# A change to a kernel

A Trainium2 kernel in raw Bass. Each change is traced through the code before it is run; then its result is given, and at the end why.

## The inputs

From the reference program:

~~~python
D_MODEL = 1024
BATCH = 1
SEQ = 1024
DEPTH = 1
DEC_BATCH = 1
DEC_SEQ = 32
PAST_LEN = 128
CHUNK = 64
HEAD_DIM = 64
CONV_DIM = 256
CONV_K = 3
FOX_HEADS = 8
FOX_DIM = FOX_HEADS * HEAD_DIM
MEM_HEADS = 4
MEM_DIM = MEM_HEADS * HEAD_DIM
N_MEM = 256
MIX_DIM = CONV_DIM + FOX_DIM + MEM_DIM
IN_COLS = 3 * CONV_DIM + 3 * FOX_DIM + FOX_HEADS + MEM_DIM
D_FF = 2816
Q_BLOCK = 128
EPS = 1e-6
F32 = jnp.float32
kernel_name = 'hybrid_streaming_conv_fox_memory_step'
_drawn_inputs = setup_inputs
def setup_inputs(seed: int = 0) -> dict:
    key = jax.random.key(seed)
    ks = jax.random.split(key, 32)
    def nrm(k, shape, scale=1.0):
        return jax.random.normal(k, shape, F32) * scale
    def gain(k, n):
        return 1.0 + 0.02 * jax.random.normal(k, (DEPTH, n), F32)
    return {
        'x_prompt': nrm(ks[0], (BATCH, SEQ, D_MODEL)),
        'x_sample': nrm(ks[1], (DEC_BATCH, DEC_SEQ, D_MODEL)),
        'cache_fox_k': nrm(ks[2], (DEPTH, DEC_BATCH, PAST_LEN, FOX_HEADS, HEAD_DIM)),
        'cache_fox_v': nrm(ks[3], (DEPTH, DEC_BATCH, PAST_LEN, FOX_HEADS, HEAD_DIM)),
        'cache_fox_logf': jax.nn.log_sigmoid(2.0 + nrm(ks[4], (DEPTH, DEC_BATCH, PAST_LEN, FOX_HEADS), 0.5)),
        'state_conv': nrm(ks[5], (DEPTH, DEC_BATCH, CONV_K - 1, CONV_DIM)),
        'cache_mem_k': nrm(ks[6], (DEPTH, DEC_BATCH, N_MEM, MEM_HEADS, HEAD_DIM)),
        'cache_mem_v': nrm(ks[7], (DEPTH, DEC_BATCH, N_MEM, MEM_HEADS, HEAD_DIM)),
        'mem_prompt': nrm(ks[8], (BATCH, N_MEM, D_MODEL)),
        'norm_ffn1': gain(ks[9], D_MODEL),
        'w_ffn1_gate': nrm(ks[10], (DEPTH, D_MODEL, D_FF), D_MODEL ** -0.5),
        'w_ffn1_up': nrm(ks[11], (DEPTH, D_MODEL, D_FF), D_MODEL ** -0.5),
        'w_ffn1_down': nrm(ks[12], (DEPTH, D_FF, D_MODEL), D_FF ** -0.5),
        'norm_mix': gain(ks[13], D_MODEL),
        'w_in': nrm(ks[14], (DEPTH, D_MODEL, IN_COLS), D_MODEL ** -0.5),
        'b_forget': 2.0 + nrm(ks[15], (DEPTH, FOX_HEADS), 0.5),
        'conv_w': nrm(ks[16], (DEPTH, CONV_K, CONV_DIM), CONV_K ** -0.5),
        'conv_b': nrm(ks[17], (DEPTH, CONV_DIM), 0.02),
        'q_norm_fox': gain(ks[18], HEAD_DIM),
        'k_norm_fox': gain(ks[19], HEAD_DIM),
        'q_norm_mem': gain(ks[20], HEAD_DIM),
        'k_norm_mem': gain(ks[21], HEAD_DIM),
        'norm_mem': gain(ks[22], D_MODEL),
        'w_mem_kv': nrm(ks[23], (DEPTH, D_MODEL, 2 * MEM_DIM), D_MODEL ** -0.5),
        'w_out': nrm(ks[24], (DEPTH, MIX_DIM, D_MODEL), MIX_DIM ** -0.5),
        'norm_ffn2': gain(ks[25], D_MODEL),
        'w_ffn2_gate': nrm(ks[26], (DEPTH, D_MODEL, D_FF), D_MODEL ** -0.5),
        'w_ffn2_up': nrm(ks[27], (DEPTH, D_MODEL, D_FF), D_MODEL ** -0.5),
        'w_ffn2_down': nrm(ks[28], (DEPTH, D_FF, D_MODEL), D_FF ** -0.5),
        'norm_final': gain(ks[29], D_MODEL),
    }
def setup_inputs(seed=0):
    import zlib
    import numpy as np
    out = dict(_drawn_inputs(seed))
    spreads = {}
    factors = {'cache_fox_logf': 33.176,
     'norm_ffn1': 4.687,
     'conv_b': 34.477,
     'q_norm_fox': 48.733,
     'k_norm_fox': 7.917,
     'q_norm_mem': 8.0,
     'k_norm_mem': 11.071,
     'norm_mem': 2.786,
     'norm_ffn2': 7.963,
     'norm_final': 8.569,
     'state_conv': 3.53}
    for name, (base, spread) in spreads.items():
        noise = np.random.default_rng([zlib.crc32(name.encode()), seed]).standard_normal(out[name].shape)
        drawn = base * np.exp(spread * noise) if base else spread * noise
        out[name] = __import__('jax').numpy.asarray(drawn.astype(out[name].dtype))
    for name, factor in factors.items():
        out[name] = (out[name] * factor).astype(out[name].dtype)
    return out
~~~

## The kernel

This version passes the check below. Parts that the changes do not touch are left out, as marked.

~~~python
import concourse.bass as bass
import concourse.mybir as mybir
from concourse.alu_op_type import AluOpType as ALU
from contextlib import ExitStack, nullcontext
F32 = mybir.dt.float32
F32R = mybir.dt.float32r
BF16 = mybir.dt.bfloat16
ACT = mybir.ActivationFunctionType
AX = mybir.AxisListType
P = 128
EPS = 1e-6
MASKED = -1e30
EXP_LN_SET = "natural_log_exp_and_others"
SILU_SET = "silu_and_others"
def hybrid_step(nc, i, o):
    D = i["x_prompt"].shape[2]
    SEQ = i["x_prompt"].shape[1]
    DEC = i["x_sample"].shape[1]
# ... lines 19 to 26 left out
    T = SEQ + DEC
# ... lines 28 to 45 left out
    with ctx:
        def sb(name, shape, dt=F32, scope=ctx):
            return scope.enter_context(nc.sbuf_tensor(name, shape, dt))
        def sem(name):
            return ctx.enter_context(nc.semaphore(name))
        PS = ctx.enter_context(nc.psum_tensor("banks", [P, 8 * 512], F32))
        def bank(b, n, rows=P):
            return PS[0:rows, 512 * b:512 * b + n]
# ... lines 54 to 127 left out
        mixf = sb("mix_f32", [P, T], F32, ms_)
# ... lines 129 to 148 left out
        wfh = sb("wf_hi", [P, KT, P], F32R, cs)
        wfl = sb("wf_lo", [P, KT, P], F32R, cs)
# ... lines 151 to 158 stand in the diff
        Q1 = sb("q_hi_lo", [P, PAIR, T], F32R, xs)
        Q2 = sb("q_hi_and_max", [P, PAIR, T], F32R, xs)
# ... lines 161 to 168 left out
        PRT = sb("probsT", [P, 4, 512], F32, xs)
        junk = sb("scores_minusF", [P, SEQ], F32, xs)
        nF = sb("minusF", [P, PAIR, KEYS], F32, xs)
        memtok1 = sb("mem_by_token", [P, D], F32, xs)
        xs.close()
# ... lines 174 to 187 left out
        memf = [b[:, 0:4 * NMEM].rearrange("p (k n) -> p k n", k=4) for b in (mixf, vT)]
# ... lines 189 to 202 left out
        FFN = semaphores("ffn", "gate_loaded up_loaded gate_sums up_sums gate_hi up_hi gate_lo up_lo gate_sums_lo "
                         "up_sums_lo gate_done up_done gate_m1 up_m1 gate_c up_c silu prod stored forms forms_hi forms_lo "
# ... lines 205 to 207 left out
        NORM = {1: semaphores("norm", "squares sums mean rough dve hi lo")}
        fg = semaphores("forget", "wloaded wsplit proj dve act past turned copied stored")
# ... lines 210 to 216 stand in the diff
        s_xkeep, s_xback = sem("x_kept"), sem("x_back")
        mp = semaphores("memprep", "loaded scaled act dve turned hi lo")
        fin = semaphores("final", "turned dve act gain stored_a stored_b stored_c")
        row_stored = (fin["stored_a"], fin["stored_b"], fin["stored_c"])
        ITER = {"conv": CONV // P, "fox": FOX // P, "mem": MEM // P}
        MIXER = [(k, it) for k in ("conv", "fox", "mem") for it in range(ITER[k])]
        ATTEND = MIXER[ITER["conv"]:ITER["conv"] + ITER["fox"]]
        NG = len(ATTEND)
        MEMV = ITER["conv"] + NG
# ... lines 226 to 238 left out
        PROJ = {"fox": [(x, b, c) for b, x in enumerate("qkv") for c in range(3)]}
        PBANK = {"fox": [0, 1, 2, 3, 4, 5, 0, 1, 7]}
        NORMED = {k: [n for n, u in enumerate(PROJ[k]) if u[0] != "v"] for k in PROJ}
        SUMS_IN = {"fox": {n: n - 1 for n in range(1, 7)}}
# ... lines 243 to 286 left out
        BLOCKS = {k: key_blocks(k) for k in FULL}
        PARTS = {k: [(n, u[0], u[6], DEC if u[4] == SEQ else 512, 512 * (u[4] // 512))
# ... lines 289 to 298 left out
        NPROJ = {k: len(PROJ[k]) for k in PROJ}
        NSQ = {k: len(NORMED[k]) for k in PROJ}
        NRM = {k: nrm_count(k, NSQ[k] - 1) for k in PROJ}
        NV = {"fox": 3}
        NTT = {k: len(TT[k]) for k in TT}
        NB = {k: len(BLOCKS[k]) for k in BLOCKS}
# ... lines 305 to 308 left out
        def half_rows(j):
            return slice(HD * j, HD * j + HD)
# ... lines 311 to 324 left out
        ROWS = [[(PT, j) for j in range(PAIR)]] + [[(t, j), (t + 1, j)] for j in range(PAIR) for t in range(0, PT, 2)]
        MEM_S = [4, 5]
        MEM_OUT = [[1, 2, 6, 2, 1, 6], [2, 1, 6, 0, 7, 6]]
        MB, MR = 12, len(ROWS)
# ... lines 329 to 335 left out
        def mem_block(p, n):
            x, e = divmod(n, 2)
            j, c = divmod(x, 3)
            q0, w = (512 * c, 512) if c < 2 else (SEQ, DEC)
            return x, j, MEM_KV * p + P * e + (NMEM if c == 2 else 0), 4 * p + e + (2 if c == 2 else 0), q0, w, e == 0
        def mem_rows(p, i):
# ... lines 342 to 352 stand in the diff
        CPIECES = [(0, CN, 0, 0), (CN, CN, 0, 1), (2 * CN, SEQ - 2 * CN, 0, 2), (SEQ, DEC, 2, 2)]
        CBANK = [[6, 4, 5, 7, 0, 1, 2, 3, 6], [4, 5, 6, 7, 0, 1, 2, 3, 4]]
# ... lines 355 to 366 left out
        OBANK = [3, 4, 5, 2, 1, 0, 7, 6]
        OLAST = [3, 2, 1, 0]
        def out_bank(c, d):
            return OLAST[d % 4] if c == 2 else OBANK[d]
# ... lines 371 to 387 left out
        def products(n):
            r = []
            for u in range(NU * n, NU * n + NU):
                zs = RUNS[u][2]
                for which in ("gate", "up"):
                    for x, z in enumerate(zs):
                        b0 = 3 * x if len(zs) == 2 or which == "gate" else 3
# ... lines 395 to 449 left out
        def _(sp):
# ... lines 451 to 648 left out
            def store_tokens(g):
# ... lines 650 to 655 left out
                sp.wait_ge(A["tcopied"], upto(NTT, g + 1))
                dst = o["fox_v_prompt"][0, 0].rearrange("(t p) h d -> p t (h d)", p=P)
                for j in range(PAIR):
                    sp.dma_start(dst[:, :, c + HD * j:c + HD * j + HD], VO[:, 0:PT, j, half_rows(j)])\
                      .then_inc(A["stored"], 16)
                    sample = o["fox_v_sample"][0, 0].rearrange("p h d -> p (h d)")
                    sp.dma_start(sample[:, c + HD * j:c + HD * j + HD], VO[0:DEC, PT, j, half_rows(j)])\
                      .then_inc(A["stored"], 16)
            def store_mem_tokens(p):
                c = p * P
                sp.wait_ge(A["tcopied"], mem(p, "tcopied", 1))
                dst = o["mem_k_prompt"][0, 0].rearrange("(t p) h d -> p t (h d)", p=P)
                sp.dma_start(dst[:, :, c:c + P], ktok[:, 2 * p:2 * p + 2, :]).then_inc(A["stored"], 16)
                sp.wait_ge(A["tcopied"], mem(p, "tcopied", 2))
                dst = o["mem_v_prompt"][0, 0].rearrange("(t p) h d -> p t (h d)", p=P)
                for j in range(PAIR):
                    sp.dma_start(dst[:, :, c + HD * j:c + HD * j + HD], VO[:, 4 * p:4 * p + 2, j, half_rows(j)])\
                      .then_inc(A["stored"], 16)
# ... lines 674 to 682 left out
            sp.dma_start(negF_rows, FN[:, :]).then_inc(fg["stored"], 16)
            sp.wait_ge(fg["stored"], 16)
# ... lines 685 to 687 left out
            with nc.allow_non_contiguous_dma(reason="8 columns"):
                sp.dma_start(o["fox_logf_prompt"][0, 0].rearrange("(t p) h -> p t h", p=P), ltok[:, 0:PT, :])\
                  .then_inc(fg["stored"], 16)
                sp.dma_start(o["fox_logf_sample"][0, 0], ltok[0:DEC, PT, :]).then_inc(fg["stored"], 16)
            for t in range(2):
                sp.dma_start(memtok[t], memory[:, t, :]).then_inc(mp["loaded"], 16)
            for g, (kind, it) in enumerate(ATTEND):
# ... lines 695 to 697 left out
                if g + 1 < NG:
                    load_minusF(g + 1)
                    load_cached(g + 1)
# ... lines 701 to 707 stand in the diff
            sp.wait_ge(W["lo"], 3 * len(MIXER))
            sp.wait_ge(A["proj"], mem(1, "proj", 2))
# ... lines 710 to 713 left out
            sp.wait_ge(MIX["stored"], 16 * MEMV)
            for x in range(2):
                sp.dma_start(hl[:, 3 * x:3 * x + 3, :].bitcast(F32), mix_rows[3 * x:3 * x + 3].rearrange("b p n -> p b n"))\
                  .then_inc(MIX[f"loaded{x}"], 16)
# ... lines 718 to 724 stand in the diff
            sp.wait_ge(OUT["lo"], 4)
            load_w_out(7)
            for p in range(2):
                sp.wait_ge(A["pv"], mem(p, "pv", MB))
                sp.wait_ge(A["stored"], mem(p, "stored", 48))
# ... lines 730 to 741 left out
            for n, done in enumerate(row_stored):
                sp.wait_ge(done, 16 * len(range(n, NT, 3)))
            sp.wait_ge(CONVS["stored"], 32 * ITER["conv"])
            sp.wait_ge(fg["stored"], 48)
# ... lines 746 to 852 left out
        def _(act):
# ... lines 854 to 968 left out
            def final_squares(r):
                tiles = FRUNS[r]
                for x, t in enumerate(tiles):
# ... lines 972 to 979 left out
                    act.activation(astg[0:n].rearrange("p a j n -> p (a j n)")[:, 0:D], bank(FBANK[t], D, n), ACT.Square,
                                   scale=float(D) ** -0.5, accum_out=f_cols(r, 0)[0:n, x:x + 1]).then_inc(fin["act"], 1)
# ... lines 982 to 1106 left out
            def conv_step(it):
                L = CONVS
                for p, (s, w, sh, c) in enumerate(CPIECES):
# ... lines 1110 to 1116 left out
                    act.activation(cacc[:, s:s + w], cin[:, s + sh + 2:s + sh + 2 + w], ACT.Identity,
                                   bias=cvw[:, 3, it:it + 1], scale=cvw[:, 2, it:it + 1]).then_inc(L["act"], 1)
# ... lines 1119 to 1122 left out
            def forget_log():
                act.wait_ge(fg["dve"], 4)
                act.activation(fe[:, :], fe[:, :], ACT.Exp, scale=-1.0).then_inc(fg["act"], 1)
                act.wait_ge(fg["act"], 1)
                act.activation(fe[:, :], fe[:, :], ACT.Ln, bias=onec[0:FH, 0:1]).then_inc(fg["act"], 1)
            def w_out_hi(b):
                act.wait_ge(OUT[f"loaded{b % 4}"], 32)
# ... lines 1130 to 1136 stand in the diff
                proj0, sq0, nrm0, tt0, b0 = (upto(n, g) for n in (NPROJ, NSQ, NRM, NTT, NB))
                def head_rough(m):
# ... lines 1139 to 1146 left out
                def k_hi(c):
# ... lines 1148 to 1151 left out
                    for j in range(PAIR):
                        act.activation(KS1[half_rows(j), j, s:s + w], kT[half_rows(j), s:s + w], ACT.Copy)\
                            .then_inc(A["khi"], 1)
                def q_hi(c):
                    s, w = CHUNKS[c]
                    act.wait_ge(A["nrm"], nrm0 + nrm_count(kind, c))
                    for q in (Q1, Q2):
                        for j in range(PAIR):
                            act.activation(q[half_rows(j), j, s:s + w], qT[half_rows(j), s:s + w], ACT.Copy)\
                                .then_inc(A["qhi"], 1)
                def tokens(q):
                    what, t0, nt, b, at = TT[kind][q]
                    act.wait_ge(A["tturned"], tt0 + max(x for x, y in enumerate(TT[kind]) if y[0] == what and y[3] == b) + 1)
                    n = tile_rows(kind, t0)
                    src = PS[0:n, 512 * b + at:512 * b + at + nt * P].rearrange("p (t n) -> p t n", t=nt)
                    if what == "k":
                        act.activation(ktok[0:n, t0:t0 + nt, :], src, ACT.Copy).then_inc(A["tcopied"], 1)
                        return
                    for j in range(PAIR):
                        mm = act.activation(VO[0:n, t0:t0 + nt, j, half_rows(j)], src[:, :, half_rows(j)], ACT.Copy)
                    mm.then_inc(A["tcopied"], 1)
                def maxima(x):
                    act.wait_ge(A["mturned"], 5 * g + x + 1)
                    if x == 0:
                        act.activation(Q2[HD:HD + 1, 0, SEQ:T], PS[HD:HD + 1, 512 * 2:512 * 2 + DEC], ACT.Copy,
                                       scale=-1.0)
                        act.activation(Q2[0:1, 1, SEQ:T], PS[0:1, 512 * 2 + DEC:512 * 2 + 2 * DEC], ACT.Copy,
                                       scale=-1.0).then_inc(A["mcopied"], 1)
# ... lines 1180 to 1182 left out
                    act.activation(Q2[r:r + 1, j, 512 * h:512 * h + 512], PS[r:r + 1, 512 * b:512 * b + 512], ACT.Copy,
                                   scale=-1.0).then_inc(A["mcopied"], 1)
                def exps(n):
                    j, kc, kr, vo, q0, w = BLOCKS[kind][n][0:6]
                    act.wait_ge(A["keyed"], b0 + n + 1)
                    if b0 + n >= 4:
                        act.wait_ge(A["pv"], b0 + n - 3)
                    dst = PRT[0:kr, (b0 + n) % 4, 0:w]
# ... lines 1191 to 1205 stand in the diff
                    act.activation(vT[:, s:s + w], bank(PBANK[kind][n], w), ACT.Copy).then_inc(A["vcopied"], 1)
                if g == 0:
                    forget_log()
                for n, (what, _, c) in enumerate(PROJ[kind]):
# ... lines 1210 to 1231 left out
                    if n == 7:
                        act.wait_ge(A["stored"], upto(NSTORED, g))
                        tokens(0)
                for q in range(1, 5):
                    tokens(q)
                for x in range(3):
# ... lines 1238 to 1244 stand in the diff
                        v_copy(8)
# ... lines 1246 to 1259 stand in the diff
                    if t:
                        act.wait_ge(mp["act"], t)
# ... lines 1262 to 1281 left out
            def mem_past(p):
                act.wait_ge(A["cturned"], mem(p, "cturned", 1))
                act.wait_ge(A["kdve"], 4 * upto(NKP, NG))
                s = MEM_KV * p + NMEM
                act.activation(kT[:, s:s + NMEM], bank(5 if p else 0, NMEM), ACT.Copy).then_inc(A["past"], 1)
            def mem_k_hi(p):
# ... lines 1288 to 1290 left out
                for j in range(PAIR):
                    act.activation(KS1[half_rows(j), j, s:s + w], kT[half_rows(j), s:s + w], ACT.Copy)\
                        .then_inc(A["khi"], 1)
            def mem_q_hi(p, c):
# ... lines 1295 to 1298 left out
                for q in MEM_Q[p]:
                    for j in range(PAIR):
                        act.activation(q[half_rows(j), j, s:s + w], qT[half_rows(j), s:s + w], ACT.Copy)\
                            .then_inc(A["qhi"], 1)
# ... lines 1303 to 1306 left out
            def mem_tokens(p):
                act.wait_ge(A["stored"], upto(NSTORED, NG))
                act.wait_ge(A["tturned"], mem(p, "tturned", 2 if p else 1))
                c = 512 if p else 512 * 3
                act.activation(ktok[:, 2 * p:2 * p + 2, :], PS[:, c:c + 2 * P].rearrange("p (t n) -> p t n", t=2),
                               ACT.Copy).then_inc(A["tcopied"], 1)
                act.wait_ge(A["tturned"], mem(p, "tturned", 2))
                c = 512 + 2 * P if p else 512 * 4
                src = PS[:, c:c + 2 * P].rearrange("p (t n) -> p t n", t=2)
                for j in range(PAIR):
                    mm = act.activation(VO[:, 4 * p:4 * p + 2, j, half_rows(j)], src[:, :, half_rows(j)], ACT.Copy)
                mm.then_inc(A["tcopied"], 1)
            def mem_maxima(p, x):
                Q2p, b = MEM_Q[p][1], 512 * TURN_BANK[p]
                act.wait_ge(A["mturned"], mem(p, "mturned", x + 1))
                if x == 0:
                    act.activation(Q2p[HD:HD + 1, 0, SEQ:T], PS[HD:HD + 1, b:b + DEC], ACT.Copy, scale=-1.0)
                    act.activation(Q2p[0:1, 1, SEQ:T], PS[0:1, b + DEC:b + 2 * DEC], ACT.Copy, scale=-1.0)\
                        .then_inc(A["mcopied"], 1)
# ... lines 1326 to 1328 left out
                act.activation(Q2p[r:r + 1, j, 512 * h:512 * h + 512], PS[r:r + 1, b:b + 512], ACT.Copy, scale=-1.0)\
                    .then_inc(A["mcopied"], 1)
            def mem_exps(p, n):
                w = mem_block(p, n)[5]
                act.wait_ge(A["keyed"], mem(p, "keyed", n + 1))
                if n >= 4:
                    act.wait_ge(A["pv"], mem(p, "pv", n - 3))
                elif p:
                    act.wait_ge(A["pv"], mem(0, "pv", MB - 3 + n))
# ... lines 1338 to 1356 stand in the diff
                mem_rough(0, 0)
                mem_squares(0, 1)
# ... lines 1359 to 1388 left out
                for n in range(MB):
                    mem_exps(0, n)
                    if n == 1:
# ... lines 1392 to 1411 stand in the diff
            for b in range(4, KT - 1):
# ... lines 1413 to 1415 left out
            ffn(1, lambda c: act.wait_ge(OUT["resid"], KT * min(c + 1, 3)),
                lambda: act.wait_ge(OUT["done"], 2 * KT + 5), lambda: None)
# ... lines 1418 to 1420 left out
        def _(dve):
# ... lines 1422 to 1427 left out
            def rstd(sem_, at, ms, r0, r):
                dve.scalar_tensor_tensor(r, ms, EPS, r0, ALU.add, ALU.mult).then_inc(sem_, 1)
                dve.wait_ge(sem_, at + 1)
                dve.scalar_tensor_tensor(r, r, -0.5, r0, ALU.mult, ALU.mult).then_inc(sem_, 1)
                dve.wait_ge(sem_, at + 2)
                dve.scalar_tensor_tensor(r, r, 1.5, r0, ALU.add, ALU.mult).then_inc(sem_, 1)
                dve.wait_ge(sem_, at + 3)
            def chunk_sums(n, c):
                N, w = NORM[n], CHUNKS[c][1]
                dve.wait_ge(N["squares"], c + 1)
                for st, half in enumerate((4, 2)):
                    if st:
                        dve.wait_ge(N["sums"], 3 * c + st)
                    dve.tensor_tensor(nsq[:, 0:half, 0:w], nsq[:, 0:half, 0:w], nsq[:, half:2 * half, 0:w],
                                      ALU.add).then_inc(N["sums"], 1)
# ... lines 1443 to 1445 left out
                dve.tensor_tensor(nsum[:, 0:w], nsq[:, 0, 0:w], nsq[:, 1, 0:w], ALU.add).then_inc(N["sums"], 1)
# ... lines 1447 to 1829 left out
            def attend(g):
                kind, it = ATTEND[g]
                proj0, sq0, nrm0, b0 = (upto(n, g) for n in (NPROJ, NSQ, NRM, NB))
# ... lines 1833 to 1835 left out
                def normed(m):
# ... lines 1837 to 1843 left out
                    for what, c0, p0, pn in pieces(kind, n):
                        b = 512 * PBANK[kind][n] + p0
                        dve.scalar_tensor_tensor(dst[what][:, c0:c0 + pn], PS[:, b:b + pn], gains[what],
                                                 hr[:, p0:p0 + pn], ALU.mult, ALU.mult).then_inc(A["nrm"], 1)
                def k_parts(c):
# ... lines 1849 to 1852 left out
                    for j in range(PAIR):
                        dve.tensor_copy(KS1[half_rows(1 - j), j, s:s + w], kT[half_rows(j), s:s + w])\
                           .then_inc(A["kdve"], 1)
                    for j in range(PAIR):
                        dve.wait_ge(A["khi"], 2 * upto(NKP, g) + 2 * c + j + 1)
                        r = half_rows(j)
                        dve.tensor_tensor(KS2[r, j, s:s + w], kT[r, s:s + w], KS1[r, j, s:s + w].bitcast(F32),
                                          ALU.subtract).then_inc(A["kdve"], 1)
                def q_lo(c):
                    s, w = CHUNKS[c]
                    for j in range(PAIR):
                        dve.wait_ge(A["qhi"], 12 * g + 4 * c + j + 1)
                        r = half_rows(j)
                        dve.tensor_tensor(Q1[half_rows(1 - j), j, s:s + w], qT[r, s:s + w],
                                          Q1[r, j, s:s + w].bitcast(F32), ALU.subtract).then_inc(A["qlo"], 1)
                def smax(n):
# ... lines 1869 to 1873 left out
                    dve.wait_ge(A["scores"], 18 * g + n + 1)
                    if 18 * g + n:
                        dve.wait_ge(A["smax"], 18 * g + n)
                    dve.tensor_tensor_reduce(junk[0:rows, 0:w], PS[0:rows, b:b + w], nF[0:rows, j, k0:k0 + w], 1.0,
                                             -3e38, ALU.add, ALU.max, m).then_inc(A["smax"], 1)
                def mixed(x):
# ... lines 1880 to 1896 stand in the diff
                    normed(m)
                    if g == 0 and m == 1:
# ... lines 1899 to 1909 left out
                for n in range(18):
                    smax(n)
                for x in range(6):
                    mixed(x)
            def memory_scaled():
                dve.wait_ge(mp["act"], 2)
                dve.tensor_scalar(tiny[:, 2:4], tiny[:, 0:2], 1.0 / D, None, ALU.mult).then_inc(mp["dve"], 1)
                dve.wait_ge(mp["act"], 4)
                rstd(mp["dve"], 1, tiny[:, 2:4], tiny[:, 14:16], tiny[:, 12:14])
                for t in range(2):
                    dve.tensor_scalar(memtok[t], memtok[t], tiny[:, 12 + t:13 + t], None, ALU.mult)\
                       .then_inc(mp["scaled"], 1)
            def mem_normed(p, m):
# ... lines 1923 to 1929 left out
                if what == "q":
                    if p:
                        dve.wait_ge(A["qhi"], mem(0, "qhi", 4 * c + 4))
# ... lines 1933 to 1935 left out
                dve.scalar_tensor_tensor(dst, bank(MEM_BANK[p][n], w), gains, hr[:, 0:w], ALU.mult, ALU.mult)\
                   .then_inc(A["nrm"], 1)
            def mem_k_parts(p):
# ... lines 1939 to 1941 left out
                for j in range(PAIR):
                    dve.tensor_copy(KS1[half_rows(1 - j), j, s:s + w], kT[half_rows(j), s:s + w])\
                       .then_inc(A["kdve"], 1)
                for j in range(PAIR):
                    dve.wait_ge(A["khi"], mem(p, "khi", j + 1))
                    r = half_rows(j)
                    dve.tensor_tensor(KS2[r, j, s:s + w], kT[r, s:s + w], KS1[r, j, s:s + w].bitcast(F32),
                                      ALU.subtract).then_inc(A["kdve"], 1)
            def mem_q_lo(p, c):
                s, w = CHUNKS[c]
                q = MEM_Q[p][0]
                for j in range(PAIR):
                    dve.wait_ge(A["qhi"], mem(p, "qhi", 4 * c + j + 1))
                    r = half_rows(j)
                    dve.tensor_tensor(q[half_rows(1 - j), j, s:s + w], qT[r, s:s + w], q[r, j, s:s + w].bitcast(F32),
                                      ALU.subtract).then_inc(A["qlo"], 1)
            def mem_smax(p, first, last):
                for i in range(first, last + 1):
                    rows = TILES[ROWS[i][0][0]][1]
                    b = 512 * mem_rows(p, i)
                    if p and i == 0:
                        dve.wait_ge(A["mturned"], mem(0, "mturned", 5))
                    dve.wait_ge(A["scores"], mem(p, "scores", i + 1))
                    dve.reduce_max(mcol[0:rows, HD + 2 * i:HD + 2 * i + 2],
                                   PS[0:rows, b:b + 2 * NMEM].rearrange("p (a n) -> p a n", a=2), axis=AX.X)\
                       .then_inc(A["smax"], 1)
            def mem_mixed(p, x):
# ... lines 1969 to 1984 stand in the diff
                dve.wait_ge(MIX["stored"], 16 * MEMV)
# ... lines 1986 to 2038 left out
        def _(pe):
# ... lines 2040 to 2080 left out
            def pair_product(n, which, u, s, z, b0, by_block, means):
                f = FFN
                G, D, C = GSLOT if which == "gate" else USLOT, f[f"{which}_done"], f[f"{which}_c"]
# ... lines 2084 to 2228 left out
            def attend(g):
                kind, it = ATTEND[g]
                proj0, sq0, nrm0, tt0, b0 = (upto(n, g) for n in (NPROJ, NSQ, NRM, NTT, NB))
                v = ITER["conv"] + g
                def head_sums(m):
# ... lines 2234 to 2236 left out
                    pe.wait_ge(A["squares"], sq0 + m + 1)
# ... lines 2238 to 2244 stand in the diff
                    pe.wait_ge(A["ck_loaded"], 16 * g + 16)
                    pe.wait_ge(A["nrm"], nrm0 + nrm_count(kind, 0))
                    pe.transpose(PS[:, 0:P], ck[:, 0, :], ident[:, :]).then_inc(A["cturned"], 1)
                def bank_free(n):
                    b = PBANK[kind][n]
                    if b in PBANK[kind][:n]:
                        pe.wait_ge(A["nrm"], nrm0 + nrm_count(kind, PBANK[kind].index(b)))
# ... lines 2252 to 2258 stand in the diff
                            pe.wait_ge(fg["dve"], 5)
                    elif g == 0 and n == 5:
# ... lines 2261 to 2269 left out
                def turn_tokens(q):
                    what, t0, nt, b, at = TT[kind][q]
                    if what == "k":
                        pe.wait_ge(A["nrm"], nrm0 + NRM["fox"])
# ... lines 2274 to 2279 left out
                    mm.then_inc(A["tturned"], 1)
                def scores(n):
# ... lines 2282 to 2285 left out
                    if n == 0:
                        pe.wait_ge(A["nrm"], nrm0 + NRM[kind])
                        pe.wait_ge(A["qhi"], 12 * g + 12)
                        pe.wait_ge(A["qlo"], 6 * g + 6)
# ... lines 2290 to 2293 left out
                    elif n in (2, 3):
                        pe.wait_ge(A["tcopied"], tt0 + n)
                    if unit_after(kind, n):
                        pe.wait_ge(A["smax"], 18 * g + unit_after(kind, n))
# ... lines 2298 to 2314 left out
                def turn_four(j, h):
                    if j:
# ... lines 2317 to 2319 left out
                        else:
                            pe.wait_ge(A["tcopied"], tt0 + NTT[kind])
                    elif h:
                        pe.wait_ge(A["tcopied"], tt0 + 1)
                        if g == 0:
                            pe.wait_ge(fg["copied"], 5)
                    else:
                        pe.wait_ge(A["mcopied"], 5 * g + 1)
                    for t in range(4):
                        mm = turn_max(2 + PT * j + 4 * h + t, (2, 3, 7, 7)[2 * j + h], t * P)
                    mm.then_inc(A["mturned"], 1)
                def keyed(n):
                    j, kc, kr, vo, q0, w, ob, oc, first, last, diag = BLOCKS[kind][n]
                    if n == 0:
                        pe.wait_ge(A["mcopied"], 5 * g + 3)
                        pe.wait_ge(A["kdve"], 4 * upto(NKP, g + 1))
                    elif n == len(FULL[kind]):
                        pe.wait_ge(A["mcopied"], 5 * g + 5)
                    if n >= 3:
                        pe.wait_ge(A["expd"], b0 + n - 2)
# ... lines 2340 to 2345 left out
                    mm.then_inc(A["keyed"], 1)
                def e_of(vo):
                    return 6 <= vo <= PT
                def last_v(steps):
                    s, w = span(kind, 8)
                    for k in steps:
                        if k == 0:
                            pe.wait_ge(A["smax"], 18 * g + 9)
# ... lines 2354 to 2356 left out
                def weigh(n):
                    j, kc, kr, vo, q0, w, ob, oc, first, last, diag = BLOCKS[kind][n]
                    pe.wait_ge(A["expd"], b0 + n + 1)
                    if n == 0:
                        pe.wait_ge(A["tcopied"], tt0 + 5)
                    elif e_of(vo):
                        pe.wait_ge(A["tcopied"], tt0 + 7)
# ... lines 2364 to 2370 stand in the diff
                    s, w = span(kind, n)
                    if n == 8:
# ... lines 2373 to 2385 left out
                scores(0)
                scores(1)
                turn_tokens(3)
                scores(2)
                scores(3)
                turn_tokens(4)
                scores(4)
                turn_max(0, 2, 0)
                turn_max(1, 2, DEC).then_inc(A["mturned"], 1)
                for n in range(5, 8):
                    scores(n)
                turn_four(0, 0)
                scores(8)
                scores(9)
# ... lines 2400 to 2402 left out
                for n in range(NB[kind] + 2):
                    if n < NB[kind]:
# ... lines 2405 to 2529 left out
            def mem_product(p, n):
                what, c = MEMP[p][n]
                s, w = mem_span(p, n)
                b = "qkv".index(what)
# ... lines 2534 to 2540 stand in the diff
                    pe.wait_ge(A["past"], mem(0, "past", 1))
                elif n in (2, 3):
                    pe.wait_ge(A["nrm"], mem(0, "nrm", 4 * n))
                elif n == 4:
                    pe.wait_ge(A["tcopied"], mem(0, "tcopied", 1))
# ... lines 2546 to 2549 left out
                for k in range(KT):
                    woven(p, n, k)
                    ks = slice(k * P, (k + 1) * P)
                    mm = split3(pe, bank(MEM_BANK[p][n], w), w_hi[:, ks], w_lo[:, ks], xh[:, k, s:s + w], xl[:, k, s:s + w],
# ... lines 2554 to 2560 stand in the diff
            def mem_keyed(p, n):
                x, j, kc, vo, q0, w, first = mem_block(p, n)
                if n == 0:
                    pe.wait_ge(A["mcopied"], mem(p, "mcopied", 3 if p else 5))
                    pe.wait_ge(A["kdve"], mem(p, "kdve", 4))
                elif p and n == 6:
                    pe.wait_ge(A["mcopied"], mem(p, "mcopied", 5))
                if n >= 2:
                    pe.wait_ge(A["expd"], mem(p, "expd", n - 1))
# ... lines 2570 to 2572 left out
                pe.matmul(dst, KS2[:, j, kc:kc + P], q2[:, j, q0:q0 + w], start=False, stop=True).then_inc(A["keyed"], 1)
            def mem_bank_free(p, x):
                if p == 0 and x < 3:
                    pe.wait_ge(A["nrm"], mem(1, "nrm", (8, 12, 12)[x]))
# ... lines 2577 to 2587 stand in the diff
                x, j, kc, vo, q0, w, first = mem_block(p, n)
                pe.wait_ge(A["expd"], mem(p, "expd", n + 1))
                if n == 0:
                    pe.wait_ge(A["tcopied"], mem(p, "tcopied", 2))
# ... lines 2592 to 2595 left out
                pe.matmul(bank(MEM_OUT[p][x], w), VO[:, vo, j, :], PRT[:, n % 4, 0:w], start=first, stop=not first)\
                  .then_inc(A["pv"], 1)
            def mem_pairs():
# ... lines 2599 to 2601 left out
                for n in range(MB + 2):
                    if n < MB:
# ... lines 2604 to 2612 left out
                for n in range(MB + 2):
                    if n < MB:
# ... lines 2615 to 2619 left out
            for g in range(NG):
                attend(g)
            mem_pairs()
            def out_product(c, d, ks):
                s, w = CHUNKS[c]
                if ks[0] == 0 and c == 1:
                    pe.wait_ge(OUT["resid"], d + 1)
# ... lines 2627 to 2633 stand in the diff
                        pe.wait_ge(MIX["lo"], k + 1)
                    h, l = (whi, wlo) if k < 4 else (woh, wol)
# ... lines 2636 to 2638 left out
                if ks[-1] == KT - 1:
                    mm.then_inc(OUT["done"], 1)
# ... lines 2641 to 2683 left out
~~~

## The check

Each version is built for the chip and then run in the instruction-level simulator with its race detector on. The run must end, and the outputs must be finite and agree with the reference within bounds. A version can fail by a data race, a semaphore race, a deadlock, NaN or inf, wrong values, a read of memory that it has not written, or a refusal by the build. The simulator fills memory that was never written with NaN and refuses most reads of bytes that still belong to an earlier tile.

## Change 1, to the kernel above

~~~diff
--- before.py
+++ after.py
@@ -151,8 +151,7 @@
         pastl = sb("past_logf", [P, FH], F32, cs)
         cs.close()
         xs = ExitStack()
-        lr = sb("sum_r0", [P, 512], F32, xs)
-        lt = sb("sum_rs", [P, 512], F32, xs)
+        lt = sb("one_over_sums", [P, 2, 512], F32, xs)
         mcol = sb("row_max", [P, HD + 20], F32, xs)
         kT = sb("kT", [P, KEYS], F32, xs)
         ck = sb("past_k", [P, 2, P], F32, xs)
@@ -210,7 +209,7 @@
         W = semaphores("w_mixer", "loaded hi lo")
         CONVS = semaphores("conv", "proj stored state_loaded act dve")
         A = semaphores("att", "ck_loaded cv_loaded minusF_loaded proj squares sums rough nrm vcopied cturned past khi kdve "
-                       "qhi qlo tturned tcopied scores smax mturned mcopied keyed expd pv rough_sum mixed stored")
+                       "qhi qlo tturned tcopied scores smax mturned mcopied keyed expd pv mixed stored")
         s_init = sem("attention_constants")
         MIX = semaphores("mix", "stored loaded0 loaded1 loaded2 hi hi_last lo")
         OUT = semaphores("w_out", "loaded0 loaded1 loaded2 loaded3 hi_early hi lo done resid")
@@ -342,11 +341,11 @@
             return ROW_BANK[p][i % len(ROW_BANK[p])]
         MEM_COUNT = dict(ck_loaded=16, cv_loaded=32, proj=5, squares=4, sums=4, rough=8, nrm=16, vcopied=1, cturned=1,
                          past=1, khi=2, kdve=4, qhi=12, qlo=6, tturned=2, tcopied=2, scores=MR, smax=MR, mturned=5,
-                         mcopied=5, keyed=MB, expd=MB, pv=MB, rough_sum=12, mixed=18, stored=48)
+                         mcopied=5, keyed=MB, expd=MB, pv=MB, mixed=12, stored=48)
         FOX_COUNT = dict(ck_loaded=16, cv_loaded=32, proj=NPROJ["fox"], squares=NSQ["fox"], sums=NSQ["fox"],
                          rough=2 * NSQ["fox"], nrm=NRM["fox"], vcopied=NV["fox"], cturned=1, past=1, khi=2 * NKP["fox"],
                          kdve=4 * NKP["fox"], qhi=12, qlo=6, tturned=NTT["fox"], tcopied=NTT["fox"], scores=18, smax=18,
-                         mturned=5, mcopied=5, keyed=NB["fox"], expd=NB["fox"], pv=NB["fox"], rough_sum=12, mixed=18,
+                         mturned=5, mcopied=5, keyed=NB["fox"], expd=NB["fox"], pv=NB["fox"], mixed=12,
                          stored=NSTORED["fox"])
         def mem(p, name, n):
             return NG * FOX_COUNT[name] + p * MEM_COUNT[name] + n
@@ -701,7 +700,7 @@
                 else:
                     load_mixer(MEMV + 1)
                     load_mem_cached(0)
-                sp.wait_ge(A["mixed"], 18 * g + 18)
+                sp.wait_ge(A["mixed"], 12 * g + 12)
                 store_mix(v)
             load_mem_cached(1)
             store_mem_tokens(0)
@@ -718,7 +717,7 @@
             for b in range(4, 7):
                 sp.wait_ge(OUT["lo"], b - 3)
                 load_w_out(b)
-            sp.wait_ge(A["mixed"], mem(0, "mixed", 18))
+            sp.wait_ge(A["mixed"], mem(0, "mixed", 12))
             store_mix(MEMV)
             sp.wait_ge(MIX["stored"], 16 * MEMV + 16)
             sp.dma_start(hl[:, MEMV, :].bitcast(F32), mix_rows[MEMV]).then_inc(MIX["loaded2"], 16)
@@ -1130,7 +1129,7 @@
                 act.wait_ge(A["pv"], mem(1, "pv", MB))
                 act.activation(woh[:, b - 4, :], raw[:, b - 4, :], ACT.Copy).then_inc(OUT["hi"], 1)
             def last_mix_hi():
-                act.wait_ge(A["mixed"], mem(1, "mixed", 18))
+                act.wait_ge(A["mixed"], mem(1, "mixed", 12))
                 act.activation(hh[:, KT - 1, :], mixf[:, :], ACT.Copy).then_inc(MIX["hi_last"], 1)
             def attend(g):
                 kind, it = ATTEND[g]
@@ -1191,15 +1190,6 @@
                     src = bank(SBANK[n % 3], w, kr)
                     act.activation(dst, src, ACT.Exp, bias=Ftok[0:kr, vo, it * PAIR + j:it * PAIR + j + 1])\
                         .then_inc(A["expd"], 1)
-                def sum_rough(x):
-                    n, j, b, w, s = PARTS[kind][x]
-                    r = half_rows(1 - j)
-                    act.wait_ge(A["pv"], b0 + n + 1)
-                    act.wait_ge(A["mixed"], 18 * g + 3 * x)
-                    at = 2 * (6 * g + x)
-                    act.activation(lr[r, 0:w], bank(b, w)[r], ACT.Ln).then_inc(A["rough_sum"], 1)
-                    act.wait_ge(A["rough_sum"], at + 1)
-                    act.activation(lr[r, 0:w], lr[r, 0:w], ACT.Exp, scale=-1.0).then_inc(A["rough_sum"], 1)
                 def v_copy(n):
                     s, w = span(kind, n)
                     act.wait_ge(A["proj"], proj0 + n + 1)
@@ -1238,7 +1228,6 @@
                     maxima(x)
                 if g == 0:
                     act.wait_ge(fg["copied"], 5)
-                done = 0
                 for n in range(NB[kind]):
                     exps(n)
                     if n == max(V_BEHIND):
@@ -1246,14 +1235,9 @@
                     if n == V_TURNED:
                         tokens(5)
                         tokens(6)
-                    if done < 6 and n >= PARTS[kind][done][0] + 3:
-                        sum_rough(done)
-                        done += 1
                     for h in range(2):
                         if n == TURN2[kind][h]:
                             maxima(3 + h)
-                for x in range(done, 6):
-                    sum_rough(x)
             def memory_rough():
                 act.wait_ge(mp["loaded"], 32)
                 for t in range(2):
@@ -1338,19 +1322,6 @@
                 else:
                     act.wait_ge(A["pv"], upto(NB, NG))
                 act.activation(PRT[:, n % 4, 0:w], bank(MEM_S[n % 2], w), ACT.Exp).then_inc(A["expd"], 1)
-            def mem_sum_rough(p, x):
-                w = mem_block(p, 2 * x)[5]
-                r = half_rows(1 - x // 3)
-                act.wait_ge(A["pv"], mem(p, "pv", 2 * x + 2))
-                if x:
-                    act.wait_ge(A["mixed"], mem(p, "mixed", 3 * x))
-                elif p:
-                    act.wait_ge(A["mixed"], mem(0, "mixed", 18))
-                else:
-                    act.wait_ge(A["mixed"], 18 * NG)
-                act.activation(lr[r, 0:w], bank(MEM_OUT[p][x], w)[r], ACT.Ln).then_inc(A["rough_sum"], 1)
-                act.wait_ge(A["rough_sum"], mem(p, "rough_sum", 2 * x + 1))
-                act.activation(lr[r, 0:w], lr[r, 0:w], ACT.Exp, scale=-1.0).then_inc(A["rough_sum"], 1)
             def mem_pairs():
                 memory_rough()
                 mem_squares(0, 0)
@@ -1392,20 +1363,12 @@
                         mem_rough(1, 3)
                     if n in (2, 3):
                         mem_q_hi(1, n - 1)
-                    if n in (4, 6, 8, 10):
-                        mem_sum_rough(0, n // 2 - 2)
                     if n in (8, 10, 11):
                         mem_maxima(1, (8, 10, 11).index(n))
-                mem_sum_rough(0, 4)
-                mem_sum_rough(0, 5)
                 for n in range(MB):
                     mem_exps(1, n)
                     if n in (1, 3):
                         mem_maxima(1, 3 + n // 2)
-                    if n in (4, 6, 8, 10):
-                        mem_sum_rough(1, n // 2 - 2)
-                mem_sum_rough(1, 4)
-                mem_sum_rough(1, 5)
             for g in range(NG):
                 attend(g)
             mem_pairs()
@@ -1880,17 +1843,12 @@
                     n, j, b, w, s = PARTS[kind][x]
                     r, l = half_rows(j), half_rows(1 - j)
                     b = 512 * b
-                    at = 18 * g + 3 * x
-                    dve.wait_ge(A["rough_sum"], 2 * (6 * g + x) + 2)
-                    dve.tensor_tensor(lt[l, 0:w], PS[l, b:b + w], lr[l, 0:w], ALU.mult).then_inc(A["mixed"], 1)
-                    dve.wait_ge(A["mixed"], at + 1)
-                    dve.scalar_tensor_tensor(lt[r, 0:w], lt[l, 0:w], -2.0, lr[l, 0:w], ALU.add, ALU.mult)\
-                       .then_inc(A["mixed"], 1)
-                    dve.wait_ge(A["mixed"], at + 2)
+                    dve.wait_ge(A["pv"], b0 + n + 1)
+                    dve.reciprocal(lt[r, x % 2, 0:w], PS[l, b:b + w]).then_inc(A["mixed"], 1)
+                    dve.wait_ge(A["mixed"], 2 * (6 * g + x) + 1)
                     if x == 0:
                         dve.wait_ge(MIX["stored"], 16 * (ITER["conv"] + g))
-                    dve.scalar_tensor_tensor(mixf[r, s:s + w], PS[r, b:b + w], -1.0, lt[r, 0:w], ALU.mult, ALU.mult)\
-                       .then_inc(A["mixed"], 1)
+                    dve.tensor_tensor(mixf[r, s:s + w], PS[r, b:b + w], lt[r, x % 2, 0:w], ALU.mult).then_inc(A["mixed"], 1)
                 if g == 0:
                     forget_sums()
                 for m in range(NSQ[kind]):
@@ -1969,16 +1927,12 @@
                 _, j, _, _, s, w, _ = mem_block(p, 2 * x)
                 r, l = half_rows(j), half_rows(1 - j)
                 b = 512 * MEM_OUT[p][x]
-                dve.wait_ge(A["rough_sum"], mem(p, "rough_sum", 2 * x + 2))
-                dve.tensor_tensor(lt[l, 0:w], PS[l, b:b + w], lr[l, 0:w], ALU.mult).then_inc(A["mixed"], 1)
-                dve.wait_ge(A["mixed"], mem(p, "mixed", 3 * x + 1))
-                dve.scalar_tensor_tensor(lt[r, 0:w], lt[l, 0:w], -2.0, lr[l, 0:w], ALU.add, ALU.mult)\
-                   .then_inc(A["mixed"], 1)
-                dve.wait_ge(A["mixed"], mem(p, "mixed", 3 * x + 2))
+                dve.wait_ge(A["pv"], mem(p, "pv", 2 * x + 2))
+                dve.reciprocal(lt[r, x % 2, 0:w], PS[l, b:b + w]).then_inc(A["mixed"], 1)
+                dve.wait_ge(A["mixed"], mem(p, "mixed", 2 * x + 1))
                 if x == 0:
                     dve.wait_ge(MIX["stored"], 16 * (MEMV + p))
-                dve.scalar_tensor_tensor(mixf[r, s:s + w], PS[r, b:b + w], -1.0, lt[r, 0:w], ALU.mult, ALU.mult)\
-                   .then_inc(A["mixed"], 1)
+                dve.tensor_tensor(mixf[r, s:s + w], PS[r, b:b + w], lt[r, x % 2, 0:w], ALU.mult).then_inc(A["mixed"], 1)
             def mem_pairs():
                 memory_scaled()
                 mem_normed(0, 0)
@@ -2238,7 +2192,7 @@
                     if m >= 2:
                         pe.wait_ge(A["nrm"], nrm0 + nrm_count(kind, m - 2))
                     elif g and m == 1:
-                        pe.wait_ge(A["mixed"], 18 * (g - 1) + 9)
+                        pe.wait_ge(A["mixed"], 12 * (g - 1) + 6)
                     pe.matmul(bank(6 + m % 2, w), onesH[:, :], hsq[:, m % 2, 0:w], start=True, stop=True)\
                       .then_inc(A["sums"], 1)
                 def turn_past():
@@ -2252,7 +2206,7 @@
                         if b == 0:
                             pe.wait_ge(A["past"], g + 1)
                     elif g and b in (0, 1, 4, 5):
-                        pe.wait_ge(A["mixed"], 18 * (g - 1) + {0: 12, 1: 6, 4: 15, 5: 18}[b])
+                        pe.wait_ge(A["mixed"], 12 * (g - 1) + {0: 8, 1: 4, 4: 10, 5: 12}[b])
                     elif g == 0 and n < 5:
                         consumed(ITER["conv"] - 1, 4 + n)
                         if n == 1:
@@ -2364,7 +2318,7 @@
                     if q0 == SEQ and first:
                         pe.wait_ge(A["cv_loaded"], 32 * g + 32)
                         if j:
-                            pe.wait_ge(A["mixed"], 18 * g + 3)
+                            pe.wait_ge(A["mixed"], 12 * g + 2)
                     pe.matmul(PS[:, 512 * ob + oc:512 * ob + oc + w], VO[0:kr, vo, j, :], PRT[0:kr, (b0 + n) % 4, 0:w],
                               start=first, stop=last, skip_group_check=True).then_inc(A["pv"], 1)
                 for n, (what, b, c) in enumerate(PROJ[kind]):
@@ -2534,7 +2488,7 @@
                 v = MEMV + p
                 pe.wait_ge(W["lo"], 3 * v + (min(n, 2) if p else b) + 1)
                 if p == 0 and n < 2:
-                    pe.wait_ge(A["mixed"], 18 * (NG - 1) + (6 if n else 12))
+                    pe.wait_ge(A["mixed"], 12 * (NG - 1) + (4 if n else 8))
                 elif p == 0:
                     pe.wait_ge(mp["dve"], 6)
                 elif n == 1:
@@ -2554,7 +2508,7 @@
                                 k == 0, k == KT - 1)
                 mm.then_inc(A["proj"], 1)
                 if (p, n) == (0, 1):
-                    pe.wait_ge(A["mixed"], 18 * NG)
+                    pe.wait_ge(A["mixed"], 12 * NG)
                     turn_memory()
                 if (p, n) == (0, 3):
                     mem_turn_past(0)
@@ -2577,11 +2531,11 @@
                     if x == 0:
                         pe.wait_ge(A["tcopied"], mem(1, "tcopied", 2))
                 elif p == 0:
-                    pe.wait_ge(A["mixed"], mem(0, "mixed", (6, 3, 9)[x - 3]))
+                    pe.wait_ge(A["mixed"], mem(0, "mixed", (4, 2, 6)[x - 3]))
                 elif x < 3:
-                    pe.wait_ge(A["mixed"], mem(0, "mixed", (12, 15, 18)[x]))
+                    pe.wait_ge(A["mixed"], mem(0, "mixed", (8, 10, 12)[x]))
                 elif x == 5:
-                    pe.wait_ge(A["mixed"], mem(1, "mixed", 9))
+                    pe.wait_ge(A["mixed"], mem(1, "mixed", 6))
                 else:
                     pe.wait_ge(A["smax"], mem(1, "smax", MR))
             def mem_weigh(p, n):
@@ -2627,7 +2581,7 @@
                 elif ks[0] == 0 and c == 2:
                     pe.wait_ge(OUT["resid"], KT + OBANK.index(OLAST[d]) + 1 if d < 4 else KT * 2 + d % 4 + 1)
                 elif ks[0] == 0 and OBANK[d] in (0, 1, 2, 6, 7):
-                    pe.wait_ge(A["mixed"], mem(1, "mixed", {0: 12, 1: 6, 2: 3, 6: 18, 7: 15}[OBANK[d]]))
+                    pe.wait_ge(A["mixed"], mem(1, "mixed", {0: 8, 1: 4, 2: 2, 6: 12, 7: 10}[OBANK[d]]))
                 for k in ks:
                     if c == 0:
                         pe.wait_ge(OUT["lo"], k + 1)
~~~

### Trace

1. Hunks in order.
 - Allocation: `lr` and `lt`, each `[P, 512]`, become one `lt [P, 2, 512]` first in `xs`.
 - Semaphore list: `rough_sum` goes.
 - Counts: `mixed` 18 to 12 in `MEM_COUNT` and `FOX_COUNT`, `rough_sum` gone.
 - SP: waits on `mixed` 12g+12 and `mem(0,"mixed",12)`.
 - ACT: `last_mix_hi` waits `mem(1,"mixed",12)`; `sum_rough`, `mem_sum_rough` and all their calls, with `done`, go.
 - DVE: `mixed` and `mem_mixed` use `reciprocal` and `tensor_tensor`, and wait on `pv`.
 - PE: every printed threshold on `mixed` is rescaled, in `head_sums`, bank-free waits, `weigh`, `mem_product`, `mem_bank_free`, `out_product`.

2. Space. Before, 2048 + 2048 bytes per partition; after, 2 × 512 × 4 = 4096. `mcol`, `kT` and everything later in `xs` keep their offsets, so overlays made after `xs.close()` fall on the same neighbours. Growth is zero.

3. Operand legality. `dve.reciprocal(lt[r, x % 2, 0:w], PS[l, b:b + w])` has one PSUM fp32 input and an SBUF fp32 output. For j=0, r is 0..63 and l is 64..127. Can output partitions differ from input partitions? The kernel's `tensor_copy(KS1[half_rows(1 - j)...], kT[half_rows(j)...])` shifts by the same 64 rows, and the old middle instruction wrote `lt[r]` from `lt[l]`. The second instruction reads `PS[r]` and `lt[r]`, one PSUM input and one SBUF input, both starting on the same partition. The Trainium skill's PSUM page allows at most one PSUM tensor input on VectorE; that is met. The two-SBUF-inputs hang does not concern this instruction, with its one PSUM input and one SBUF input.

4. Values. The old pair formed lt = s·r0, then (lt − 2)·r0, then multiplied by −1: that is (2 − s·r0)·r0, one Newton step for 1/s. The new form is 1/s directly with a positive sign, and the −1.0 factor has gone with it. Signs agree. Sums come from the same half of the bank, `l`, and weighted values from `r`. Shapes are w=512 or DEC=32, within the 512 columns of a slot.

5. Read after write on `lt`. Group g=0, x=0: reciprocal raises `mixed` to 1, the wait is 2·0+1 = 1, then the product raises it to 2. x=1: reciprocal gives 3, wait 3. A middle trip, g=1, x=3: wait 2·(6+3)+1 = 19; before it come 18 increments from nine complete parts plus the reciprocal. Last, x=5 of g: wait 12g+11, final value 12g+12. In memory pairs, p=1, x=5: 12·NG + 12 + 11. Only DVE raises `mixed`, so no value is reachable without its own reciprocal.

6. Write after read on a slot. Does the reciprocal of x overwrite slot x%2 while product x−2 still reads it? The wait inside x−1 asks for 2(x−1)+1, which includes product x−2's increment, 2(x−1). DVE passed that wait before issuing x. At a group boundary, x=0 takes slot 0, last read by x=4, which the wait of x=5 covered. The fox-to-memory boundary has the same arithmetic, since `mem` starts at 12·NG.

7. Data for the reciprocal. Formerly ACT waited on `pv` at b0+n+1, and DVE followed through `rough_sum`. Now DVE waits `A["pv"], b0 + n + 1` itself, with `b0` bound in DVE's `attend` from `NB`. The memory form waits `mem(p,"pv",2x+2)`; part x consists of blocks 2x and 2x+1, so its last matmul makes that count. PE raises `pv` on the matmul itself, so this is a completion signal.

8. Bank release. Old thresholds were all multiples of 3. Fox: 9→6, 12→8, 6→4, 15→10, 18→12; `weigh` 3→2. Memory: (6,3,9)→(4,2,6), (12,15,18)→(8,10,12), 9→6. `out_product`: 12,6,3,18,15→8,4,2,12,10. `mem_product`: 6 or 12→4 or 8. Check bank 0 with `MEM_OUT[1] = [2,1,6,0,7,6]`: x=3 ends at 8, correct; bank 7, x=4, ends at 10; bank 6, x=5, ends at 12; bank 2, x=0, ends at 2. For pair 0, bank 2's second use x=3 must wait for x=1, value 4: correct. Bank 1's second use x=4 waits 2, and bank 6's x=5 waits 6. Both PSUM reads of a part lie before its even count.

9. `mixf` against its stores. The wait on `MIX["stored"]` at x=0 still precedes the first write of `mixf` in the group; the reciprocal before it touches only `lt`. SP stores after 12g+12, after product 5.

10. Deadlock. DVE's dependence on ACT's `rough_sum` is replaced by the earlier `pv` event that ACT itself needed, and ACT's waits on `mixed` vanish. No printed edge is added that was not already implied, so no printed cycle can form. A hidden leftover `mixed` threshold cannot be judged from the page.

11. Lost ordering through ACT. The removed blocks made ACT wait for the last `pv` of a group and for five finished parts. What could ACT now write too early in group g+1?
 - `PRT`: `exps` keeps `A["pv"], b0 + n - 3`; n=0 needs the block four earlier. The first memory blocks wait `upto(NB, NG)`, pair 1 waits `MB - 3 + n`.
 - `VO`: `tokens` waits `tturned`, raised by PE transposes issued after the old weighs. The TensorE page states that its matmuls complete in program order, and transposes are matmuls.
 - `KS1`: the old DVE reads end with `kdve`, which PE's `keyed` awaits before ACT's `exps` can pass. `mem_past` waits `kdve` explicitly.
 - `Q1`, `Q2`: DVE reads end with `qlo`, awaited by PE at `scores(0)`.
 - `q_hi`, which writes `Q1` and `Q2`, already waits on the group's `nrm`.

12. At the memory boundary `memory_rough` starts right after `exps` and no longer follows the last `pv`. Its activation's destination is left out; if it were `PRT`, PE's last weighs could race. The printed lines do not show that. `memf[0]` lies on `mixf`, but PE waits `mixed` 12·NG before `turn_memory`, so its transposed data cannot arrive early. `woh` writes in `w_out_hi` retain their own `pv` wait, and `last_mix_hi` waits the full 12.

13. Does DVE now collide with ACT in a bank? ACT no longer reads output banks for sums, which removes one reader. ACT's `maxima` reads precede any PE group later placed in the same bank, and DVE reads only after that group's last `pv`. No new overlap appears.

14. Weighing. Counts, slots, operand rules and bank releases agree for first, middle and last parts. The riskiest new access is the reciprocal reading `PS[l, b:b + w]` without ACT between, closed by `dve.wait_ge(A["pv"], b0 + n + 1)`. What remains is the lost indirect ordering of ACT at `memory_rough`, whose destination is unseen. The forecast is a pass.

Verdict before the run: it passes the check (chance of passing: 82 in 100).

### Result

The version passed the check. It also gave the right result on a Trainium2 chip.

## Why change 1 passed

A near version failed with a data race:

~~~text
RaceCondition: Single-core race (core 0)
WRITE(sum_rs) without proper synchronization with prior op READ(sum_rs) which is DVE instruction #898, but this WRITE is only synchronized with DVE instructions through #897.
Prior Instruction I-8005 : DVE TensorTensor wait:S[mix_stored]>=32 out=[dt.float32@mix_f32_set:[[1056, 64], [1, 512]]] in=[dt.float32@banks_set:[[4096, 64], [1, 512]], dt.float32@sum_rs_set:[[512, 64], [1, 512]]] op=AluOpType.mult  update:S[att_mixed]++1
Current Instruction I-8007 : DVE Reciprocal wait:S[att_pv]>=12 out=[dt.float32@sum_rs_set:[[512, 64], [1, 512]]] in=[dt.float32@banks_set+262656:[[4096, 64], [1, 512]]]  update:S[att_mixed]++1
~~~

From that version to this one:

~~~diff
--- before.py
+++ after.py
@@ -152,6 +152,5 @@
         cs.close()
         xs = ExitStack()
-        sb("beside_sums", [P, 512], F32, xs)
-        lt = sb("sum_rs", [P, 512], F32, xs)
+        lt = sb("one_over_sums", [P, 2, 512], F32, xs)
         mcol = sb("row_max", [P, HD + 20], F32, xs)
         kT = sb("kT", [P, KEYS], F32, xs)
@@ -1846,9 +1845,9 @@
                     b = 512 * b
                     dve.wait_ge(A["pv"], b0 + n + 1)
-                    dve.reciprocal(lt[r, 0:w], PS[l, b:b + w]).then_inc(A["mixed"], 1)
+                    dve.reciprocal(lt[r, x % 2, 0:w], PS[l, b:b + w]).then_inc(A["mixed"], 1)
                     dve.wait_ge(A["mixed"], 2 * (6 * g + x) + 1)
                     if x == 0:
                         dve.wait_ge(MIX["stored"], 16 * (ITER["conv"] + g))
-                    dve.tensor_tensor(mixf[r, s:s + w], PS[r, b:b + w], lt[r, 0:w], ALU.mult).then_inc(A["mixed"], 1)
+                    dve.tensor_tensor(mixf[r, s:s + w], PS[r, b:b + w], lt[r, x % 2, 0:w], ALU.mult).then_inc(A["mixed"], 1)
                 if g == 0:
                     forget_sums()
@@ -1930,9 +1929,9 @@
                 b = 512 * MEM_OUT[p][x]
                 dve.wait_ge(A["pv"], mem(p, "pv", 2 * x + 2))
-                dve.reciprocal(lt[r, 0:w], PS[l, b:b + w]).then_inc(A["mixed"], 1)
+                dve.reciprocal(lt[r, x % 2, 0:w], PS[l, b:b + w]).then_inc(A["mixed"], 1)
                 dve.wait_ge(A["mixed"], mem(p, "mixed", 2 * x + 1))
                 if x == 0:
                     dve.wait_ge(MIX["stored"], 16 * (MEMV + p))
-                dve.tensor_tensor(mixf[r, s:s + w], PS[r, b:b + w], lt[r, 0:w], ALU.mult).then_inc(A["mixed"], 1)
+                dve.tensor_tensor(mixf[r, s:s + w], PS[r, b:b + w], lt[r, x % 2, 0:w], ALU.mult).then_inc(A["mixed"], 1)
             def mem_pairs():
                 memory_scaled()
~~~

The easiest break is the reuse of `lt` on VectorE. In the near version every part used the same `lt[r, 0:w]`. The message pairs part 0's product (`mix_stored>=32`, reading `sum_rs` on 64 partitions) with part 1's `Reciprocal` (`pv>=12`, input in bank 1), which overwrites those bytes. The last wait on `mixed` before that `Reciprocal` was part 0's own `dve.wait_ge(A["mixed"], 2 * (6 * g + x) + 1)`, which stands before the product. That asks for 1 and covers part 0's reciprocal but not the product, #898; the message says that the write is synchronized only through #897. Queue order alone did not satisfy the checker; the rule comes from the message.

Here `lt[r, x % 2, 0:w]` sends part 1 to the other slot. Part 2 returns to slot 0 only after part 1's wait for 3, which needs both increments of part 0. In general, the wait in part x−1 covers the product of x−2. Six parts per group keep the parity across groups, and `mem(p, "mixed", 2 * x + 1)` continues the same count from `12 * NG`.

The `pv` waits order the bank reads after the matmuls. The passing kernel before the change was safe with one `lt` because ACT's Ln waited on `mixed` at `18 * g + 3 * x` and DVE then waited on `rough_sum`. This version also gave the right result on the chip; the near version on a chip is not run.

The trace in hindsight. The forecast was right. Step 6 decided it: it asks whether the reciprocal of x overwrites a slot still read by product x−2, and closes it with the wait 2(x−1)+1 in part x−1, also across groups. Steps 5, 7 and 8 recount correctly. Step 10 is false where it says "ACT's waits on `mixed` vanish": `last_mix_hi` keeps one, now `mem(1, "mixed", 12)`, as the trace's own step 1 lists. Step 12 left the destination of `memory_rough` open, and steps 11 and 13 leaned on unprinted issue order for `VO` and for the `maxima` reads. The clean run reports no race in any of these places.

To carry over. When a change removes another engine's step between two VectorE instructions, check which wait covered the last read of the scratch tile before its next write. With two alternating slots, check that the wait inside the intervening part reaches the older reader's increment, including across group boundaries.
